# A change to a kernel

A Trainium2 kernel in Tile. Each change is traced through the code before it is run; then its result is given, and at the end why.

## The inputs

From the reference program:

~~~python
D_MODEL = 1024
BATCH = 1
SEQ = 256
DEPTH = 2
GRID_W = 64
CTX_LEN = 256
N_HEADS = 8
Q_LORA = 256
KV_LORA = 128
QK_NOPE = 64
QK_ROPE = 32
V_HEAD = 64
ATT_WIDTH = N_HEADS * V_HEAD
ATT_SCALE = (QK_NOPE + QK_ROPE) ** -0.5
ROPE_BASE = 10000.0
Q_BLOCK = 128
FOURIER_WIDTH = 256
POOL_WINDOWS = (2, 4, 8, 16)
POOL_GROUP = 64
POOL_WIDTH = POOL_GROUP * len(POOL_WINDOWS)
N_BRANCH = 3
IN_WIDTH = Q_LORA + KV_LORA + QK_ROPE + FOURIER_WIDTH + POOL_WIDTH + N_BRANCH * D_MODEL
SPLITS = (Q_LORA, Q_LORA + KV_LORA, Q_LORA + KV_LORA + QK_ROPE,
          Q_LORA + KV_LORA + QK_ROPE + FOURIER_WIDTH,
          Q_LORA + KV_LORA + QK_ROPE + FOURIER_WIDTH + POOL_WIDTH)
PEER_HEADS = 8
N_KEYS = 128
N_EXPERTS = N_KEYS * N_KEYS
PEER_QDIM = 256
PEER_TOPK = 16
TOKEN_BLOCK = 128
EPS = 1e-6
kernel_name = "hybrid_mla_fnet_pool_peer_dit"
_drawn_inputs = setup_inputs
def setup_inputs(seed: int = 0) -> dict:
    key = jax.random.key(seed)
    ks = jax.random.split(key, 25)
    D = D_MODEL
    def n(k, shape, s):
        return jax.random.normal(k, shape, jnp.float32) * s
    return {
        "x": n(ks[0], (BATCH, SEQ, D), 1.0),
        "c": n(ks[1], (BATCH, D), 1.0),
        "ctx": n(ks[2], (BATCH, CTX_LEN, D), 1.0),
        "c_ctx": n(ks[3], (D,), 1.0),
        "w_mod": n(ks[4], (DEPTH, D, 6 * D), 0.5 * D ** -0.5),
        "b_mod": n(ks[5], (DEPTH, 6 * D), 0.01),
        "norm1_g": 1.0 + n(ks[6], (DEPTH, D), 0.02),
        "norm2_g": 1.0 + n(ks[7], (DEPTH, D), 0.02),
        "w_in": n(ks[8], (DEPTH, D, IN_WIDTH), D ** -0.5),
        "b_gate": n(ks[9], (DEPTH, N_BRANCH * D), 0.01),
        "q_norm_g": 1.0 + n(ks[10], (DEPTH, Q_LORA), 0.02),
        "w_uq": n(ks[11], (DEPTH, Q_LORA, N_HEADS * (QK_NOPE + QK_ROPE)), Q_LORA ** -0.5),
        "kv_norm_g": 1.0 + n(ks[12], (DEPTH, KV_LORA), 0.02),
        "w_ukv": n(ks[13], (DEPTH, KV_LORA, N_HEADS * (QK_NOPE + V_HEAD)), KV_LORA ** -0.5),
        "w_oa": n(ks[14], (DEPTH, ATT_WIDTH, D), ATT_WIDTH ** -0.5),
        "w_ob": n(ks[15], (DEPTH, FOURIER_WIDTH, D), FOURIER_WIDTH ** -0.5),
        "w_grp": n(ks[16], (DEPTH, len(POOL_WINDOWS), POOL_GROUP, POOL_GROUP), POOL_GROUP ** -0.5),
        "pool_scale": 1.0 + n(ks[17], (DEPTH, POOL_WIDTH), 0.02),
        "w_oc": n(ks[18], (DEPTH, POOL_WIDTH, D), POOL_WIDTH ** -0.5),
        "w_out": n(ks[19], (DEPTH, D, D), D ** -0.5),
        "w_pq": n(ks[20], (DEPTH, D, PEER_HEADS * PEER_QDIM), D ** -0.5),
        "peer_keys": n(ks[21], (DEPTH, PEER_HEADS, 2, N_KEYS, PEER_QDIM // 2), (PEER_QDIM // 2) ** -0.5),
        "peer_down": n(ks[22], (DEPTH, N_EXPERTS, D), D ** -0.5),
        "peer_up": n(ks[23], (DEPTH, N_EXPERTS, D), PEER_HEADS ** -0.5),
        "final_g": 1.0 + n(ks[24], (D,), 0.02),
    }
def setup_inputs(seed=0):
    import zlib
    import numpy as np
    out = dict(_drawn_inputs(seed))
    spreads = {}
    factors = {'ctx': 3.859,
     'b_mod': 3.771,
     'norm1_g': 6.151,
     'norm2_g': 34.944,
     'b_gate': 8.0,
     'q_norm_g': 8.0,
     'kv_norm_g': 8.0,
     'pool_scale': 8.0,
     'final_g': 8.174}
    for name, (base, spread) in spreads.items():
        noise = np.random.default_rng([zlib.crc32(name.encode()), seed]).standard_normal(out[name].shape)
        drawn = base * np.exp(spread * noise) if base else spread * noise
        out[name] = __import__('jax').numpy.asarray(drawn.astype(out[name].dtype))
    for name, factor in factors.items():
        out[name] = (out[name] * factor).astype(out[name].dtype)
    return out
~~~

## The kernel

This version passes the check below. Parts that the changes do not touch are left out, as marked.

~~~python
import math
from contextlib import ExitStack
from itertools import repeat, zip_longest
import numpy as np
import concourse.bass as bass
import concourse.tile as tile
from concourse import mybir
F32 = mybir.dt.float32
F32R = mybir.dt.float32r
BF = mybir.dt.bfloat16
U32 = mybir.dt.uint32
I32 = mybir.dt.int32
AF = mybir.ActivationFunctionType
OP = mybir.AluOpType
AX = mybir.AxisListType
D = 1024
T = 256
TT = 2 * T
NH = 8
SCALE = 96 ** -0.5
EPS = 1e-6
NEG = -3.0e38
WINDOWS = (2, 4, 8, 16)
CB = 4
NB = 128 // CB
TG = 16
EARLY0, EARLY1 = 48, 56
ROWS_O, ROWS_A, ROWS_S, ROWS_N = 1, 0.6, 0.3, 1.25
SC0, SC1, R0, R1 = 0.5, 0.5, (0.36, 0.26, 0.22), (0.53, 0.4, 0.32)
LD_FX, LD_O, LD_R0, LD_R1, LD_M0, LD_M1 = 0, 3, 0, 0, 3, 4
FILL = (0, 3, 6)
PARTS = ((1, 3), (2, 5), (4,))
F11, F12, F10, F02 = (0, 2, 5), (0, 10, 0), (1, 2, 4), (0, 1, 2)
LD_S = -3
START = (9, 1, 5, 1, 2, 5)
NS = 128
ND = TT - NS
class Net:
    def __init__(self, nc, tc, ctx, h):
        self.nc, self.tc, self.h = nc, tc, h
        ec = ctx.enter_context
        self.c = ec(tc.tile_pool(name="const", bufs=1))
        self.w = ec(tc.tile_pool(name="weights", bufs=3))
        self.f = ec(tc.tile_pool(name="work", bufs=2))
        self.k = ec(tc.tile_pool(name="route", bufs=2))
        self.ps = ec(tc.tile_pool(name="psum", bufs=2, space=bass.MemoryType.PSUM))
        self.dr = ec(tc.tile_pool(name="dram", bufs=1, space=bass.MemoryType.DRAM))
        self.mods, self.AB = {}, {}
        self.nsplit, self.ldve = 0, 3
        self.rowgen = iter(())
    def acc(self, shape):
        return self.ps.tile(shape, F32, name="acc", tag="acc", bufs=6)
    def mm(self, shape):
        return self.ps.tile(shape, F32, name="mm", tag="mm", bufs=2)
    def f1(self, shape, dt=F32):
        return self.f.tile(shape, dt, name="f1", tag="f1", bufs=6)
    def f2(self, shape, dt=F32):
        return self.f.tile(shape, dt, name="f2", tag="f2", bufs=15)
    def f8(self, shape, dt=F32):
        return self.f.tile(shape, dt, name="f8", tag="f8", bufs=5)
    def wraw(self, src, shape):
        r = self.f2(shape)
        self.nc.sync.dma_start(r, src)
        return r
    def wpart(self, src, shape):
        nc = self.nc
        r = self.w.tile(shape, F32, name="raw", tag="raw", bufs=6)
        nc.sync.dma_start(r, src)
        H = self.w.tile(shape, F32R, name="wh", tag="wh", bufs=6)
        L = self.w.tile(shape, F32R, name="wl", tag="wl", bufs=6)
        nc.scalar.copy(H, r)
        self.nsplit += 1
        v = self.ldve
        on_dve = self.nsplit % v == 0 if v > 0 else v < 0 and self.nsplit % -v != 0
        eng = nc.vector if on_dve else nc.gpsimd
        ins = eng.tensor_sub(L, r, H.bitcast(F32))
        if eng is nc.gpsimd:
            self.last = ins.ins
        return H, L
    def wsplit(self, src, shape):
        n = shape[1] // 2
        return [self.wpart(src[:, i * n:(i + 1) * n], [128, n] + shape[2:]) for i in range(2)]
    def mm3(self, out, wH, wL, xH, xL, first, last):
        t = self.nc.tensor
        t.matmul(out, lhsT=wH, rhs=xH, start=first, stop=False)
        t.matmul(out, lhsT=wL, rhs=xH, start=False, stop=False)
        t.matmul(out, lhsT=wH, rhs=xL, start=False, stop=last)
    def mmk(self, out, W, xH, xL, k0, k1):
        for k in range(k0, k1):
            H, L = W[k // 4]
            self.mm3(out, H[:, k % 4, :], L[:, k % 4, :], xH(k), xL(k), k == k0, k == k1 - 1)
    def setup(self):
        nc, c, h = self.nc, self.c, self.h
        def ld(name, shape):
            t = c.tile(shape, F32, name=name)
            nc.sync.dma_start(t, h[name])
            return t
        self.cv = ld("cv", [128, 8, 2])
        self.bmod = ld("bmod", [128, 2, 6, 8])
        self.hH = c.tile([128, 8, TT], F32R, name="hH")
        self.hL = c.tile([128, 8, TT], F32R, name="hL")
        self.ckvn = c.tile([128, TT], F32, name="ckvn")
        self.kr = c.tile([128, TT], F32, name="kr")
        z = c.tile([128, 8, 4], F32, name="z")
        sg = c.tile([128, 8, 2], F32, name="sg")
        nc.scalar.activation(sg, self.cv, AF.Sigmoid)
        nc.vector.tensor_mul(z[:, :, 0:2], sg, self.cv)
        sh = c.tile([128, 8, 2], F32R, name="sh")
        nc.vector.tensor_copy(sh, z[:, :, 0:2])
        nc.vector.tensor_sub(z[:, :, 2:4], z[:, :, 0:2], sh.bitcast(F32))
        self.sc4 = c.tile([128, 8, 4], F32, name="sc4")
        nc.vector.tensor_copy(self.sc4, z)
        self.sel = ld("sel", [4, 2])
        for l in range(2):
            self.mods[l] = c.tile([128, 6, 8, 2], F32, name=f"mods{l}")
            for w in (1, 2):
                self.AB[l, w] = c.tile([128, 8, 2], F32, name=f"ab{l}{w}")
    def setup1(self):
        nc, c, h = self.nc, self.c, self.h
        self.xT = c.tile([128, 8, TT], F32, name="xT")
        nc.sync.dma_start(self.xT[:, :, 0:T], h["xt"][:, :, 0:T])
        self.ones = c.tile([128, 128], F32, name="ones")
        nc.vector.memset(self.ones, 1.0)
        self.g1 = c.tile([128, 2, 8], F32, name="g1")
        nc.sync.dma_start(self.g1, h["g1"])
        self.ident = c.tile([128, 128], F32, name="ident")
        nc.sync.dma_start(self.ident, h["ident"])
    def setup2(self):
        nc, c, h = self.nc, self.c, self.h
        def ld(name, shape):
            t = c.tile(shape, F32, name=name)
            nc.sync.dma_start(t, h[name])
            return t
        self.g2 = ld("g2", [128, 2, 8])
        self.qg = ld("qg", [128, 2, 2])
        self.kg = ld("kg", [128, 2])
        self.bg = ld("bg", [128, 2, 24])
        self.hbg = c.tile([128, 2, 24], F32, name="hbg")
        nc.vector.tensor_scalar(self.hbg, self.bg, 0.5, None, op0=OP.mult)
        self.pscale = ld("pscale", [128, 2, 2])
        self.dup = ld("dup", [128, 128])
        self.tab = ld("tab", [128, TT])
        nc.sync.dma_start(self.xT[:, :, T:TT], h["xt"][:, :, T:TT])
        it = self.f2([128, 128, 4])
        nc.sync.dma_start(it, h["iota4"])
        self.iota4 = c.tile([128, 128, 4], BF, name="iota4b")
        nc.vector.tensor_copy(self.iota4, it)
        self.iota16 = c.tile([128, 16], BF, name="iota16b")
        nc.vector.tensor_copy(self.iota16, it[:, 0:16, 0])
    def mod_steps(self, l, *parts):
        nc, late = self.nc, None
        for part in parts:
            sc = [self.f2([128, 4, 128], F32R) for _ in range(2)]
            for i in range(2):
                nc.vector.memset(sc[i].bitcast(F32), 0.0)
                nc.vector.tensor_copy(sc[i][:, :, 0:4], self.sc4[:, 4 * i:4 * i + 4, :])
            yield
            for q in range(2):
                p = self.acc([128, 512])
                c0 = part * D + q * 512
                for k in range(8):
                    H, L = self.wpart(self.h["wmod"][l, k * 128:(k + 1) * 128, c0:c0 + 512], [128, 512])
                    x = sc[k // 4][:, k % 4, :]
                    nc.tensor.matmul(p, lhsT=x, rhs=H, start=(k == 0), stop=False)
                    nc.tensor.matmul(p, lhsT=x, rhs=L, start=False, stop=(k == 7))
                    if k == 3 and late:
                        self.mod_out(l, *late)
                    if k % 2 and k < 7:
                        yield
                m4 = self.f2([4, 512])
                nc.scalar.copy(m4, p[0:4, :])
                late = part, q, m4
                yield
        self.mod_out(l, *late)
    def mod_out(self, l, part, q, m4):
        nc = self.nc
        mp = self.mm([128, 4, 2])
        for n in range(4):
            nc.tensor.matmul(mp[:, n, :], lhsT=m4[:, n * 128:(n + 1) * 128], rhs=self.sel, start=True, stop=True)
        ns = slice(4 * q, 4 * q + 4)
        nc.vector.tensor_tensor(self.mods[l][:, part, ns], mp,
                                self.bmod[:, l, part, ns].unsqueeze(2).to_broadcast([128, 4, 2]), op=OP.add)
        if q and part in (1, 4):
            g = self.g1 if part == 1 else self.g2
            nc.vector.scalar_tensor_tensor(self.AB[l, 1 if part == 1 else 2], self.mods[l][:, part], 1.0,
                                           g[:, l, :].unsqueeze(2).to_broadcast([128, 8, 2]),
                                           op0=OP.add, op1=OP.mult)
    def rstd(self, sq, n):
        nc = self.nc
        ss = self.mm([128, 2])
        for t in range(2):
            for i, x in enumerate(sq):
                nc.tensor.matmul(ss[:, t:t + 1], lhsT=x[:, t * 128:(t + 1) * 128], rhs=self.ones[:, 0:1],
                                 start=(i == 0), stop=(i == len(sq) - 1))
        w = self.k.tile([128, 3, 2], F32, name="rs", tag="rs", bufs=2)
        v, r = w[:, 0], w[:, 1]
        nc.vector.tensor_scalar(v, ss, 1.0 / n, EPS, op0=OP.mult, op1=OP.add)
        self.newton(v, r, w[:, 2])
        dg = self.f1([128, 2, 128])
        for t in range(2):
            nc.vector.tensor_scalar(dg[:, t, :], self.ident, r[:, t:t + 1], None, op0=OP.mult)
        return dg
    def newton(self, v, r, t):
        nc = self.nc
        nc.vector.tensor_scalar(r.bitcast(I32), v.bitcast(I32), -0.5, float(0x5F3759DF), op0=OP.mult, op1=OP.add)
        for _ in range(3):
            nc.vector.scalar_tensor_tensor(t, r, -0.5, r, op0=OP.mult, op1=OP.mult)
            nc.vector.tensor_mul(t, t, v)
            nc.vector.scalar_tensor_tensor(r, t, 1.5, r, op0=OP.add, op1=OP.mult)
    def bcast(self, dg):
        nc = self.nc
        q = self.mm([128, T])
        for t in range(2):
            nc.tensor.matmul(q[:, t * 128:(t + 1) * 128], lhsT=self.ones, rhs=dg[:, t, :], start=True, stop=True)
        return q
    def xnorm(self, s, fill=iter(()), few=0, pre=0):
# ... lines 217 to 219 left out
        for k2 in range(4):
            sq = self.f2([128, 2, T])
            for k in range(2):
                nc.scalar.activation(sq[:, k, :], self.xT[:, 2 * k2 + k, ts], AF.Square)
# ... lines 224 to 228 left out
    def norm(self, l, which, s, fill=iter(()), few=(0, 0, 0)):
        return self.modulate(l, which, s, self.unit(s, fill, few[1], few[0]), fill, few[2])
    def unit(self, s, fill=iter(()), few=0, pre=0):
        ts = slice(s * T, (s + 1) * T)
        r = self.xnorm(s, fill, few, pre)
        out = []
        for k2 in range(4):
            t = self.f2([128, 2, T])
            self.nc.vector.tensor_mul(t, self.xT[:, 2 * k2:2 * k2 + 2, ts], r.unsqueeze(1).to_broadcast([128, 2, T]))
            out.append(t)
        return out
    def modulate(self, l, which, s, xs, fill=iter(()), few=0):
        nc = self.nc
        ts = slice(s * T, (s + 1) * T)
        A, B = self.AB[l, which], self.mods[l][:, 0 if which == 1 else 3]
        for k2, t in enumerate(xs):
            ks = slice(2 * k2, 2 * k2 + 2)
            for k in range(2):
                n = 2 * k2 + k
                nc.vector.tensor_scalar(t[:, k, :], t[:, k, :], A[:, n, s:s + 1], B[:, n, s:s + 1],
                                        op0=OP.mult, op1=OP.add)
            nc.scalar.copy(self.hH[:, ks, ts], t)
            eng = nc.gpsimd if k2 else nc.vector
            eng.tensor_sub(self.hL[:, ks, ts], t, self.hH[:, ks, ts].bitcast(F32))
        steps(fill, few)
        return xs
    def rows_in(self, hs):
        nc = self.nc
        self.hot = self.f8([128, 2, D])
        for k2, t in enumerate(hs):
            q = self.mm([128, 2, 128])
            for k in range(2):
                nc.tensor.transpose(q[:, k, :], t[:, k, 0:NS], self.ident)
            nc.scalar.copy(self.hot[:, 0, 256 * k2:256 * k2 + 256], q.rearrange("p a b -> p (a b)"))
    def zchunk(self, l, n, s, out):
        ts = slice(s * T, (s + 1) * T)
        W = self.wsplit(self.h["winc"][l, n], [128, 8, 128])
        self.mmk(out, W, lambda k: self.hH[:, k, ts], lambda k: self.hL[:, k, ts], 0, 8)
    def keys_values(self, l, s):
# ... lines 268 to 270 left out
        self.zchunk(l, 2, s, p)
        raw = self.f1([128, T])
        nc.scalar.copy(raw, p)
        sq = self.f1([128, T])
        nc.scalar.activation(sq, p, AF.Square)
        dg = self.rstd([sq], 128)
# ... lines 277 to 279 left out
        r = self.bcast(dg)
        nc.vector.scalar_tensor_tensor(self.ckvn[:, ts], raw, self.kg[:, l:l + 1], r, op0=OP.mult, op1=OP.mult)
        raw = self.f1([128, T])
        nc.vector.tensor_mul(raw, p, self.tab[:, ts])
        p = self.mm([128, T])
        nc.tensor.matmul(p, lhsT=self.dup, rhs=raw, start=True, stop=True)
        nc.scalar.copy(self.kr[:, ts], p)
    def latents(self, l, s, out):
        nc = self.nc
        cq, sq = self.f2([128, 2, T]), self.f2([128, 2, T])
        for n in range(2):
            p = self.acc([128, T])
# ... lines 292 to 298 left out
        for n in range(2):
            nc.vector.scalar_tensor_tensor(cq[:, n, :], cq[:, n, :], self.qg[:, l, n:n + 1], r,
                                           op0=OP.mult, op1=OP.mult)
        out.append(cq)
    def mixed(self, l, s):
        nc, h = self.nc, self.h
        dft = [self.wraw(h["dft"][:, t], [128, 512]) for t in range(2)]
        wv = self.wraw(h["wuv"][l], [128, 512])
        zp = [self.acc([128, 512]) for _ in range(2)]
        for k2 in range(4):
            W = self.wsplit(h["winz"][l, k2], [128, 2, 512])
            for i in range(2):
                k, (H, L) = 2 * k2 + i, W[i]
                for t in range(2):
                    a = slice(s * T + t * 128, s * T + (t + 1) * 128)
                    m = nc.tensor.matmul
                    m(zp[t], lhsT=self.hH[:, k, a], rhs=H[:, 0], start=(k == 0), stop=False)
                    m(zp[t], lhsT=self.hH[:, k, a], rhs=L[:, 0], start=False, stop=False)
# ... lines 317 to 321 left out
    def front(self, l, s, cq, mix, extra, fill=iter(()), few=(0, 0, 0)):
# ... lines 323 to 325 left out
        TK = nkt * 128
        yoH, yoL = self.f8([128, 8, T], F32R), self.f8([128, 8, T], F32R)
        ga, gy = self.f8([128, 8, T]), self.f8([128, 8, T])
        def put(i, p, scale=None):
            if scale is None:
                nc.scalar.copy(yoH[:, i, :], p)
                nc.vector.tensor_sub(yoL[:, i, :], p, yoH[:, i, :].bitcast(F32))
            else:
                nc.scalar.activation(yoH[:, i, :], p, AF.Copy, scale=scale)
                nc.vector.scalar_tensor_tensor(yoL[:, i, :], p, scale, yoH[:, i, :].bitcast(F32),
                                               op0=OP.mult, op1=OP.subtract)
        zz, dft, wv = mix
# ... lines 338 to 360 left out
        dfc = [self.wraw(h["dfc"][:, i], [128, 2, 256]) for i in range(2)]
# ... lines 362 to 373 left out
        def gate(b, n):
            p = self.acc([128, T])
            self.zchunk(l, 4 + 8 * b + n, s, p)
            gt = self.f1([128, T]) if b else ga[:, n, :]
            nc.scalar.activation(gt, p, AF.Tanh, bias=self.hbg[:, l, 8 * b + n:8 * b + n + 1], scale=0.5)
            return gt
        for hd in range(NH):
# ... lines 381 to 385 left out
            for i in range(2):
                nc.tensor.matmul(p, lhsT=wq[:, i, hd % 2, :], rhs=cq[:, i, :], start=(i == 0), stop=(i == 1))
            Q = self.f1([128, T])
            nc.vector.tensor_mul(Q, p, self.tab[:, ts])
            p = self.mm([128, TK])
            nc.tensor.matmul(p, lhsT=wk[:, hd % 4, :], rhs=self.ckvn[:, :TK], start=True, stop=True)
            K = self.f2([128, TK])
            nc.vector.tensor_add(K, p, self.kr[:, :TK])
            g = [gate(0, hd)]
            next(extra, None)
            P = self.f.tile([128, 2, TK], F32, name="gx", tag="gx", bufs=3)
            sums = []
            for q in range(2):
                st = self.k.tile([128, 4], F32, name="st", tag="st", bufs=6)
                p = self.acc([128, TK])
                nc.tensor.matmul(p, lhsT=Q[:, q * 128:(q + 1) * 128], rhs=K, start=True, stop=True)
                nc.vector.reduce_max(st[:, 0:1], p, axis=AX.X)
                nc.vector.tensor_scalar(st[:, 1:2], st[:, 0:1], -SCALE, None, op0=OP.mult)
                nc.scalar.activation(P[:, q, :], p, AF.Exp, bias=st[:, 1:2], scale=SCALE, accum_out=st[:, 2:3])
                nc.vector.reciprocal(st[:, 3:4], st[:, 2:3])
# ... lines 406 to 409 left out
            PT = []
            for q in range(2):
                pt = self.f2([128, nkt, 128])
                p = self.acc([128, nkt, 128])
                for t in range(nkt):
                    nc.tensor.transpose(p[:, t, :], P[:, q, t * 128:(t + 1) * 128], self.ident)
                if q == 0:
                    nc.vector.tensor_copy(pt, p)
                else:
                    nc.scalar.copy(pt, p)
                PT.append(pt)
# ... lines 421 to 423 left out
            if hd % 2 == 0:
                at = self.f1([128, 2, 128])
            ap = self.acc([128, 2, 64])
            for q in range(2):
                for t in range(nkt):
                    nc.tensor.matmul(ap[:, q, :], lhsT=PT[q][:, t, :], rhs=v[t][:, hd * 64:(hd + 1) * 64],
                                     start=(t == 0), stop=(t == nkt - 1))
            for q in range(2):
                nc.vector.tensor_scalar(at[:, q, 64 * (hd % 2):64 * (hd % 2) + 64], ap[:, q, :], sums[q][:, 3:4], None,
                                        op0=OP.mult)
            W = self.wpart(h["wo"][l, hd][:, 4:8], [128, 4, 128])
            for b in range(2):
                p = self.mm([128, T])
                self.mmk(p, [None, W], lambda k: yoH[:, k, :], lambda k: yoL[:, k, :], 4 + 2 * b, 6 + 2 * b)
                nc.vector.scalar_tensor_tensor(g[1 + b], g[1 + b], 1.0, p, op0=OP.add, op1=OP.mult)
            nc.vector.tensor_add(gy[:, hd, :], g[1], g[2])
            if hd % 2:
                p = self.mm([128, T])
                for q in range(2):
                    nc.tensor.transpose(p[:, q * 128:(q + 1) * 128], at[:, q, :], self.ident)
                put(hd // 2, p)
            next(extra, None)
        old, self.ldve = self.ldve, LD_O
        mg = []
        for n in range(8):
            W = self.wpart(h["wo"][l, n][:, 0:4], [128, 4, 128])
            p = self.mm([128, T])
            self.mmk(p, [W], lambda k: yoH[:, k, :], lambda k: yoL[:, k, :], 0, 4)
            y, m = self.f1([128, T]), self.f2([128, 2, T], F32R)
            nc.vector.scalar_tensor_tensor(y, ga[:, n, :], 1.0, p, op0=OP.add, op1=OP.mult)
            nc.vector.tensor_add(y, y, gy[:, n, :])
            nc.scalar.activation(m[:, 0, :], y, AF.Copy, scale=0.5)
            nc.vector.scalar_tensor_tensor(m[:, 1, :], y, 0.5, m[:, 0, :].bitcast(F32), op0=OP.mult,
                                           op1=OP.subtract)
            mg.append(m)
            steps(self.rowgen, 1)
        drain(extra)
        for n in range(8):
            W = self.wsplit(h["wout"][l, n], [128, 8, 128])
            p = self.acc([128, T])
            self.mmk(p, W, lambda k: mg[k][:, 0, :], lambda k: mg[k][:, 1, :], 0, 8)
            nc.vector.scalar_tensor_tensor(self.xT[:, n, ts], p, self.mods[l][:, 2, n, s:s + 1],
                                           self.xT[:, n, ts], op0=OP.mult, op1=OP.add)
            steps(self.rowgen, ROWS_O)
        self.ldve = old
        return self.norm(l, 2, s, fill, few)
    def scores(self, l, s, S, extra=iter(())):
        nc, h = self.nc, self.h
        ts = slice(s * T, (s + 1) * T)
        sv = [self.k.tile([128, 16, 16], F32, name="sv", tag="sv", bufs=2) for _ in range(2)]
        si = [self.k.tile([128, 16, 16], U32, name="si", tag="si", bufs=2) for _ in range(2)]
        S += zip(sv, si)
        late = None
        for n in range(17):
            if n < 16:
                if n % 4 == 0:
                    keys = self.f2([128, 4, 128])
                    nc.sync.dma_start(keys, h["keys"][l, n // 4])
                W = self.wsplit(h["wpq"][l, n], [128, 8, 128])
                z = self.mm([128, T])
                self.mmk(z, W, lambda k: self.hH[:, k, ts], lambda k: self.hL[:, k, ts], 0, 8)
                q = self.f1([128, T])
                nc.scalar.copy(q, z)
                next(extra, None)
            if late:
# ... lines 489 to 491 left out
                for t in range(2):
                    nc.tensor.matmul(p[t][:, m % 4, :], lhsT=ql[:, t * 128:(t + 1) * 128], rhs=kl[:, m % 4, :],
                                     start=True, stop=True)
                if m % 4 == 3:
                    for t in range(2):
                        sc = self.f2([128, 4, 128])
                        nc.scalar.copy(sc, p[t])
                        for i in range(4):
                            scr = self.k.tile([128, 128], F32, name="scr1", tag="scr1", bufs=1)
                            drain(self.top16(sv[t][:, m - 3 + i, :], si[t][:, m - 3 + i, :], sc[:, i, :], scr))
            late = (n, q, keys)
    def top16(self, vals, idx, src, scr):
        v = self.nc.vector
        v.max(vals[:, 0:8], src)
        v.max_index(idx[:, 0:8], vals[:, 0:8], src)
        v.match_replace(scr, vals[:, 0:8], src, NEG)
        yield
        v.max(vals[:, 8:16], scr)
        v.max_index(idx[:, 8:16], vals[:, 8:16], scr)
    def topk(self, sv, si, out):
        nc, kp = self.nc, self.k
        ts = kp.tile([128, 8, 16], F32, name="tsc", bufs=1)
        pos = kp.tile([128, 128], U32, name="pos", bufs=1)
        for hd in range(NH):
            cd = self.f1([128, 16, 16])
            nc.vector.tensor_tensor(cd, sv[:, 2 * hd, :].unsqueeze(2).to_broadcast([128, 16, 16]),
                                    sv[:, 2 * hd + 1, :].unsqueeze(1).to_broadcast([128, 16, 16]), op=OP.add)
            scr = self.f1([128, 256])
            yield from self.top16(ts[:, hd, :], pos[:, hd * 16:(hd + 1) * 16], cd.rearrange("p a b -> p (a b)"), scr)
            yield
        sb = kp.tile([128, 16, 16], BF, name="sb", bufs=1)
        nc.vector.tensor_copy(sb, si)
        g = kp.tile([128, 8, 16], F32, name="gate", bufs=1)
        sm = kp.tile([128, 8, 2], F32, name="gsum", bufs=1)
        nc.vector.tensor_sub(g, ts, ts[:, :, 0:1].to_broadcast([128, 8, 16]))
        nc.scalar.activation(g, g, AF.Exp)
        nc.vector.reduce_sum(sm[:, :, 0], g, axis=AX.X)
        nc.vector.reciprocal(sm[:, :, 1], sm[:, :, 0])
        nc.vector.tensor_mul(g, g, sm[:, :, 1:2].to_broadcast([128, 8, 16]))
        pu = kp.tile([128, 2, 128], U32, name="pu", bufs=1)
        nc.vector.tensor_scalar(pu[:, 0, :], pos, 4, None, op0=OP.logical_shift_right)
        nc.vector.tensor_scalar(pu[:, 1, :], pos, 15, None, op0=OP.bitwise_and)
        pb = kp.tile([128, 2, 128], BF, name="pb", bufs=1)
        nc.vector.tensor_copy(pb, pu)
        ij = kp.tile([128, 2, 128], F32, name="ij", bufs=1)
        for w in range(2):
            for h2 in range(4):
                ks = slice(32 * h2, 32 * h2 + 32)
                oh = self.f1([128, 32, 16], BF)
                nc.vector.tensor_tensor(oh, self.iota16.unsqueeze(1).to_broadcast([128, 32, 16]),
                                        pb[:, w, ks].unsqueeze(2).to_broadcast([128, 32, 16]), op=OP.is_equal)
                o4 = oh.rearrange("p (h k) a -> p h k a", h=2)
                nc.vector.tensor_tensor(o4, o4, sb[:, 4 * h2 + w:4 * h2 + 4:2, :].unsqueeze(2).to_broadcast(
                    [128, 2, 16, 16]), op=OP.mult)
                nc.vector.reduce_sum(ij[:, w, ks], oh, axis=AX.X)
                yield
        out += [ij, g]
    def spread(self, ij, g):
        nc, kp = self.nc, self.k
        p = self.acc([128, 4, 128])
        nc.tensor.transpose(p[:, 0, :], ij[:, 0, :], self.ident)
        nc.tensor.transpose(p[:, 1, :], ij[:, 1, :], self.ident)
        nc.tensor.transpose(p[:, 2, :], g.rearrange("p h k -> p (h k)"), self.ident)
        ijT = kp.tile([128, 2, 128], BF, name="ijT", bufs=2)
        nc.vector.tensor_copy(ijT, p[:, 0:2, :])
        gT = kp.tile([128, 3, 128], BF, name="gT", bufs=1)
        gr = kp.tile([128, 128], F32, name="gr", bufs=1)
        nc.vector.tensor_copy(gT[:, 0, :], p[:, 2, :])
        nc.vector.tensor_sub(gr, p[:, 2, :], gT[:, 0, :])
        nc.vector.tensor_copy(gT[:, 1, :], gr)
        nc.vector.tensor_sub(gr, gr, gT[:, 1, :])
        nc.vector.tensor_copy(gT[:, 2, :], gr)
        return ijT, gT
    def gates(self, G, tg0, spread):
        nc, kp = self.nc, self.k
        ijT, gT = spread
        for t16 in range(128 // TG):
            stg = self.f8([128, 128, TG])
            for t4 in range(TG // 4):
                t0 = t16 * TG + t4 * 4
                e = self.f2([128, 2, 128, 4], BF)
                nc.vector.tensor_tensor(e, self.iota4.unsqueeze(1).to_broadcast([128, 2, 128, 4]),
                                        ijT[:, :, t0:t0 + 4].unsqueeze(2).to_broadcast([128, 2, 128, 4]),
                                        op=OP.is_equal)
                a = kp.tile([128, 3, 128, 4], BF, name="a", bufs=2)
                nc.vector.tensor_tensor(a, e[:, 0].unsqueeze(1).to_broadcast([128, 3, 128, 4]),
                                        gT[:, :, t0:t0 + 4].unsqueeze(2).to_broadcast([128, 3, 128, 4]),
                                        op=OP.mult)
                p = self.acc([128, 4, 128])
                for t in range(4):
                    for x in range(3):
                        nc.tensor.matmul(p[:, t, :], lhsT=e[:, 1, :, t], rhs=a[:, x, :, t],
                                         start=(x == 0), stop=(x == 2))
                nc.scalar.copy(stg[:, :, t4 * 4:t4 * 4 + 4], p.rearrange("p t i -> p i t"))
                if t4 < TG // 4 - 1:
                    yield
            nc.sync.dma_start(G[:, :, tg0 + t16].rearrange("b j i t -> j b i t"),
                              stg.rearrange("j (b i) t -> j b i t", i=8))
            yield
    def picks(self, ij, g):
        nc, kp = self.nc, self.k
        e = kp.tile([128, 128], I32, name="eidx", bufs=1)
        nc.vector.scalar_tensor_tensor(e, ij[:, 0, :], 128.0, ij[:, 1, :], op0=OP.mult, op1=OP.add)
        gs = kp.tile([128, 128], F32, name="gs", bufs=1)
        nc.vector.tensor_copy(gs, g.rearrange("p h k -> p (h k)"))
        return e, gs
    def rows(self, l, e, gs):
        nc, kp = self.nc, self.k
        hot = self.hot
        av = kp.tile([128, 128], F32, name="av", bufs=1)
        nc.vector.memset(hot[:, 1, :], 0.0)
        units = []
        for g in range(17):
            for k in range(8 * g, 8 * g + 8):
                units += [(0, k)] * (g < 16) + [(1, k - 8)] * (g > 0)
        def gather(up, k):
            r = self.f.tile([128, D], F32, name="gx", tag="gx", bufs=3)
            with self.tc.issue_after(self.last):
                nc.gpsimd.indirect_dma_start(out=r, out_offset=None, in_=self.h["up"][0] if up else self.h["down0"],
                                             in_offset=bass.IndirectOffsetOnAxis(ap=e[:, k:k + 1], axis=0))
            return r
        r = gather(*units[0])
        for n, (up, k) in enumerate(units):
            yield
            nxt = gather(*units[n + 1]) if n < 255 else None
            if not up:
                nc.vector.tensor_tensor_reduce(r, r, hot[:, 0, :], op0=OP.mult, op1=OP.add, scale=1.0, scalar=0.0,
                                               accum_out=av[:, k:k + 1])
            else:
                if k % 8 == 0:
                    a = av[:, k:k + 8]
                    nc.scalar.activation(a, a, AF.Gelu_apprx_tanh)
                    nc.vector.tensor_mul(a, a, gs[:, k:k + 8])
                nc.vector.scalar_tensor_tensor(hot[:, 1, :], r, av[:, k:k + 1], hot[:, 1, :], op0=OP.mult, op1=OP.add)
            r = nxt
    def rows_out(self, l):
        nc = self.nc
        for n in range(8):
            q = self.mm([128, NS])
            nc.tensor.transpose(q, self.hot[:, 1, n * 128:(n + 1) * 128], self.ident)
            nc.vector.scalar_tensor_tensor(self.xT[:, n, 0:NS], q, self.mods[l][:, 5, n, 0:1],
                                           self.xT[:, n, 0:NS], op0=OP.mult, op1=OP.add)
    def down(self, l, i, t0, n):
        nc = self.nc
        W = self.wsplit(self.h["downT"][l, i], [128, 8, 128])
        p = self.mm([128, n])
        self.mmk(p, W, lambda k: self.hH[:, k, t0:t0 + n], lambda k: self.hL[:, k, t0:t0 + n], 0, 8)
        a = self.f.tile([128, n], F32, name="ge", tag="ge", bufs=3)
        nc.scalar.activation(a, p, AF.Gelu_apprx_tanh)
        return a
    def early(self, l, E, t0, n):
        for i in range(E.shape[0]):
            self.nc.sync.dma_start(E[i], self.down(l, i, t0, n))
            yield
    def hidden(self, l, E, i, t0, n):
        if i >= E.shape[0]:
            return self.down(l, i, t0, n)
        a = self.f.tile([128, n], F32, name="ge", tag="ge", bufs=3)
        self.nc.sync.dma_start(a, E[i])
        return a
    def act(self, a, Gt, c, n):
        nc = self.nc
        x = a
        x3 = x.rearrange("p (g t) -> p g t", t=TG)
        for g0, Gg in Gt:
            y = x3[:, g0:g0 + Gg.shape[1], :]
            nc.vector.tensor_mul(y, y, Gg[:, :, c, :])
        H, L = self.f2([128, n], F32R), self.f2([128, n], F32R)
        nc.scalar.copy(H, x)
        nc.vector.tensor_sub(L, x, H.bitcast(F32))
        return H, L
    def gload(self, G, i, n):
        out = []
        for g0 in range(0, n // TG, 16):
            g1 = min(g0 + 16, n // TG)
            Gt = self.f8([128, g1 - g0, 8, TG])
            self.nc.sync.dma_start(Gt, G[i // 8][:, g0:g1])
            out.append((g0, Gt))
        return out
    def experts_both(self, l, G, E, extra, rows, tail):
        nc = self.nc
        ups = self.h["up"]
        done = [0]
        pace = paced(rows, lambda: ROWS_S if done[0] * CB + CB < E.shape[0] else ROWS_N)
        def downs(b, c0, c1, acts, Gt):
            for c in range(c0, c1):
                a = self.hidden(l, E, b * CB + c, NS, ND)
                acts.append(self.act(a, Gt, (b * CB + c) % 8, ND))
                next(pace, None)
        def part(p, Ws, acts, c, d):
            (H, L), (aH, aL), ds = Ws[c], acts[c], slice(d * 128, (d + 1) * 128)
            self.mm3(p[d], H[:, 0, ds], L[:, 0, ds], aH, aL, c == 0, c == CB - 1)
# ... lines 684 to 686 left out
        for b in range(NB):
# ... lines 688 to 690 left out
            for half in range(2):
# ... lines 692 to 702 left out
                for d in range(4):
# ... lines 704 to 707 left out
                    for s in (1, 0):
                        ts = slice(max(s * T, NS), (s + 1) * T)
                        ds = slice(ts.start - NS, ts.stop - NS)
                        nc.vector.scalar_tensor_tensor(self.xT[:, n, ts], p[d][:, ds],
                                                       self.mods[l][:, 5, n, s:s + 1], self.xT[:, n, ts],
                                                       op0=OP.mult, op1=OP.add)
                if b + 1 < NB:
                    downs(b + 1, half * CB // 2, (half + 1) * CB // 2, nxt, Gt)
                next(extra, None)
            acts = nxt
    def experts_one(self, l, G, E, s, tail):
# ... lines 719 to 722 left out
        def dn(i):
            if i % 8 == 0:
                acts["G"] = self.gload(G, i, T)
            acts[i] = self.act(self.hidden(l, E, i, s * T, T), acts["G"], i % 8, T)
# ... lines 727 to 729 left out
        for i in range(128):
            W = self.wsplit(self.h["up"][l, i * 128:(i + 1) * 128, :].rearrange("p (q n) -> p q n", q=2),
                            [128, 2, 512])
            aH, aL = acts.pop(i)
            for t in range(2):
                a = slice(t * 128, (t + 1) * 128)
                for half in range(2):
                    (H, L), m = W[half], nc.tensor.matmul
                    m(p[t][half], lhsT=aH[:, a], rhs=H[:, 0], start=(i == 0), stop=False)
                    m(p[t][half], lhsT=aH[:, a], rhs=L[:, 0], start=False, stop=False)
# ... lines 740 to 766 left out
    def final(self, l, p, rows):
        nc = self.nc
        xr, mg = rows
        w = self.k.tile([128, 4, 2], F32, name="fin", tag="fin", bufs=1)
        for t in range(2):
            o = self.f8([128, 2, 512])
            for half in range(2):
                hs = slice(half * 512, half * 512 + 512)
                nc.vector.tensor_mul(o[:, half], p[t][half], mg[:, 0, hs])
                eng = nc.vector if half else nc.gpsimd
                eng.tensor_add(o[:, half], o[:, half], xr[:, t, hs])
                sq = self.f2([128, 512])
                nc.scalar.activation(sq, o[:, half], AF.Square, accum_out=w[:, half, t:t + 1])
            v, r, u = (w[:, i, t:t + 1] for i in (2, 3, 0))
            nc.vector.tensor_tensor(v, w[:, 0, t:t + 1], w[:, 1, t:t + 1], op=OP.add)
            nc.vector.tensor_scalar(v, v, 1.0 / D, EPS, op0=OP.mult, op1=OP.add)
            self.newton(v, r, u)
            for half in range(2):
                hs = slice(half * 512, half * 512 + 512)
                nc.vector.scalar_tensor_tensor(o[:, half], o[:, half], r, mg[:, 1, hs], op0=OP.mult, op1=OP.mult)
                nc.sync.dma_start(self.h["out"][t, :, hs], o[:, half])
    def run(self):
        self.setup()
        G0 = self.dr.tile([16, 128, ND // TG, 8, TG], F32, name="G0")
        G1 = self.dr.tile([16, 128, T // TG, 8, TG], F32, name="G1")
        E0 = self.dr.tile([EARLY0, 128, ND], F32, name="E0")
        E1 = self.dr.tile([EARLY1, 128, T], F32, name="E1")
# ... lines 794 to 853 left out
    def early_routes(self, S, spread, pick):
        r1, r0 = [], []
        yield from self.topk(*S[1], r1)
        spread += self.spread(*r1)
        yield
        yield from self.topk(*S[0], r0)
        pick += self.picks(*r0)
        self.rowgen = self.rows(0, *pick)
    def routes(self, S, G, tg, fill, rates):
        r0, r1 = [], []
        drain(weave(self.topk(*S[0], r0), fill, rates[0]))
        steps(fill, 1)
        g0 = self.gates(G, tg, self.spread(*r0))
        both = (x for pair in zip_longest(chunks(g0, 2), self.topk(*S[1], r1)) for x in pair)
        drain(weave(both, fill, rates[1]))
        steps(fill, 1)
        drain(weave(self.gates(G, tg + 8, self.spread(*r1)), fill, rates[2]))
def drain(gen):
    for _ in gen:
        pass
def steps(gen, n):
    for _ in range(n):
        next(gen, None)
def chunks(gen, n):
    while True:
        for _ in range(n):
            try:
                next(gen)
            except StopIteration:
                return
        yield
def paced(gen, rate):
    a = 0.0
    while True:
        a += rate()
        while a >= 1:
            next(gen, None)
            a -= 1
        yield
def weave(gen, fill, rate):
    a = 0.0
    for _ in gen:
        yield
        a += rate
        while a >= 1:
            next(fill, None)
            a -= 1
            yield
def build(nc, tc, h):
    with ExitStack() as ctx:
        Net(nc, tc, ctx, h).run()
def _chunks(w, cols):
    l, d, _ = w.shape
    return np.ascontiguousarray(w[:, :, cols].reshape(l, d // 128, 128, -1, 128).transpose(0, 3, 2, 1, 4))
def _percol(v):
    v = v.reshape(v.shape[:-1] + (-1, 128))
    return np.ascontiguousarray(np.moveaxis(v, -1, 0))
def _constants():
    f = np.float32
    t = np.arange(T)
    ang = 2.0 * np.pi * ((t[:, None] * t[None, :]) % T) / T
    cs, sn = np.cos(ang), np.sin(ang)
    dft = np.concatenate([cs, sn], 1).reshape(2, 128, 512).transpose(1, 0, 2)
    dfc = np.stack([cs / 256.0, -sn / 256.0], 1).reshape(2, 128, 2, 256).transpose(1, 0, 2, 3)
    poolw = np.zeros((4, T, T))
    for g, w in enumerate(WINDOWS):
        for q in range(T):
            lo, hi = max(q - w // 2, 0), min(max(q - w // 2 + w, 0), T)
            poolw[g, lo:hi, q] = 1.0 / (hi - lo)
            poolw[g, q, q] -= 1.0
    poolw = poolw.reshape(2, 2, 2, 128, T).transpose(0, 3, 2, 1, 4)
    inv = (f(10000.0) ** (-np.arange(0, 16, 2, dtype=f) / f(16))).astype(f)
    ar = (t // 64).astype(f)[None, :] * inv[:, None]
    ac = (t % 64).astype(f)[None, :] * inv[:, None]
    tab = np.ones((128, TT))
    tab[96:, :T] = 0.0
    for o, a in ((0, ar), (16, ac)):
        a = a.astype(np.float64)
        tab[64 + o:72 + o, T:] = np.cos(a)
        tab[72 + o:80 + o, T:] = np.cos(a)
        tab[96 + o:104 + o, T:] = -np.sin(a)
        tab[104 + o:112 + o, T:] = np.sin(a)
    dup = np.zeros((128, 128))
    for r in range(64):
        for q in (64 + r % 32, 96 + r % 32):
            dup[q, 64 + r] = 1.0
    sel = np.array([[1, 0], [0, 1], [1, 0], [0, 1]])
    iota4 = np.broadcast_to(np.arange(128)[None, :, None], (128, 128, 4))
    c = dict(dft=dft, dfc=dfc, poolw=poolw, tab=tab, dup=dup, sel=sel, iota4=iota4, ident=np.eye(128))
    return {k: np.ascontiguousarray(v.astype(f)) for k, v in c.items()}
_SWAP = np.concatenate([np.arange(8, 16), np.arange(0, 8), np.arange(24, 32), np.arange(16, 24)])
def layout(x, c, ctx, c_ctx, w_mod, b_mod, norm1_g, norm2_g, w_in, b_gate, q_norm_g, w_uq, kv_norm_g, w_ukv,
           w_oa, w_ob, w_grp, pool_scale, w_oc, w_out, w_pq, peer_keys, peer_down, peer_up, final_g):
    a = dict(_constants())
    xt = np.concatenate([ctx[0].T, x[0].T], 1)
    a["xt"] = np.ascontiguousarray(xt.reshape(8, 128, TT).transpose(1, 0, 2))
    a["cv"] = np.ascontiguousarray(np.stack([c_ctx, c[0]], 1).reshape(8, 128, 2).transpose(1, 0, 2))
    a["wmod"] = w_mod
    a["bmod"] = np.ascontiguousarray(b_mod.reshape(2, 6, 8, 128).transpose(3, 0, 1, 2))
    a["g1"], a["g2"] = _percol(norm1_g), _percol(norm2_g)
    a["fg"] = np.broadcast_to(final_g, (128, D))
    a["qg"], a["bg"], a["pscale"] = _percol(q_norm_g), _percol(b_gate), _percol(pool_scale)
    a["kg"] = np.ascontiguousarray(kv_norm_g.T)
    pad = np.zeros((2, D, 64), w_in.dtype)
    kr = w_in[:, :, 384:416]
    win = np.concatenate([w_in[:, :, :384], pad, kr, kr[:, :, _SWAP], w_in[:, :, 928:]], 2)
    a["winc"] = _chunks(win, slice(None))
    a["winz"] = np.ascontiguousarray(w_in[:, :, 416:928].reshape(2, 4, 2, 128, 512).transpose(0, 1, 3, 2, 4))
    uq = w_uq.reshape(2, 256, NH, 96)
    uq = np.concatenate([uq, uq[..., 64:][..., _SWAP]], 3)
    a["wuq"] = np.ascontiguousarray(uq.reshape(2, 2, 128, 4, 2, 128).transpose(0, 3, 2, 1, 4, 5))
    kv = w_ukv.reshape(2, 128, NH, 128)
    uk = np.zeros_like(kv)
    uk[..., :64] = kv[..., :64]
    a["wuk"] = uk
    a["wuv"] = np.ascontiguousarray(kv[..., 64:].reshape(2, 128, 512))
    a["wo"] = _chunks(np.concatenate([w_oa, w_ob, w_oc], 1), slice(None))
    a["wout"], a["wpq"] = _chunks(w_out, slice(None)), _chunks(w_pq, slice(None))
    grp = np.zeros((2, 128, 2, 128), w_grp.dtype)
    for g in range(4):
        r = slice(64 * (g % 2), 64 * (g % 2) + 64)
        grp[:, r, g // 2, r] = w_grp[:, g]
    a["grp"] = grp
    a["keys"] = np.ascontiguousarray(
        peer_keys.reshape(2, 4, 4, 128, 128).transpose(0, 1, 4, 2, 3))
    a["downT"] = np.ascontiguousarray(
        peer_down.reshape(2, 128, 128, 8, 128).transpose(0, 1, 4, 3, 2))
    a["up"] = peer_up
    a["down0"] = peer_down[0]
    return {k: np.ascontiguousarray(v) for k, v in a.items()}
def kernel(**inputs):
# ... lines 985 to 990 left out
    for n, v in ins.items():
        arrays[f"in_{n}"] = v
        h[n] = nc.dram_tensor(f"in_{n}", v.shape, mybir.dt.from_np(v.dtype), kind="ExternalInput").ap()
    h["out"] = nc.dram_tensor("out_0", (2, 128, D), F32, kind="ExternalOutput").ap()
# ... lines 995 to 1000 left out
~~~

## The check

Each version is built for the chip and then run in the instruction-level simulator with its race detector on. The run must end, and the outputs must be finite and agree with the reference within bounds. A version can fail by a data race, a semaphore race, a deadlock, NaN or inf, wrong values, a read of memory that it has not written, or a refusal by the build. The simulator fills memory that was never written with NaN and refuses most reads of bytes that still belong to an earlier tile. Tile gives a tile its slot at its first write; tiles of one tag take their slots in the order in which the code first writes them, while other ready work may be reordered; a deadlock over slots is found when the kernel is built.

## Change 1, to the kernel above

~~~diff
--- before.py
+++ after.py
@@ -141,12 +141,12 @@
         self.dup = ld("dup", [128, 128])
         self.tab = ld("tab", [128, TT])
         nc.sync.dma_start(self.xT[:, :, T:TT], h["xt"][:, :, T:TT])
-        it = self.f2([128, 128, 4])
-        nc.sync.dma_start(it, h["iota4"])
-        self.iota4 = c.tile([128, 128, 4], BF, name="iota4b")
-        nc.vector.tensor_copy(self.iota4, it)
+        it = self.f1([128, 128])
+        nc.sync.dma_start(it, h["iota"])
+        self.iota = c.tile([128, 64, 2], BF, name="iotab")
+        nc.vector.tensor_copy(self.iota.rearrange("p a b -> p (a b)"), it)
         self.iota16 = c.tile([128, 16], BF, name="iota16b")
-        nc.vector.tensor_copy(self.iota16, it[:, 0:16, 0])
+        nc.vector.tensor_copy(self.iota16, it[:, 0:16])
     def mod_steps(self, l, *parts):
         nc, late = self.nc, None
         for part in parts:
@@ -552,15 +552,20 @@
         nc.tensor.transpose(p[:, 0, :], ij[:, 0, :], self.ident)
         nc.tensor.transpose(p[:, 1, :], ij[:, 1, :], self.ident)
         nc.tensor.transpose(p[:, 2, :], g.rearrange("p h k -> p (h k)"), self.ident)
-        ijT = kp.tile([128, 2, 128], BF, name="ijT", bufs=2)
-        nc.vector.tensor_copy(ijT, p[:, 0:2, :])
-        gT = kp.tile([128, 3, 128], BF, name="gT", bufs=1)
+        ijT = kp.tile([128, 32, 8, 2], BF, name="ijT", bufs=2)
+        gT = kp.tile([128, 32, 12, 2], BF, name="gT", bufs=1)
         gr = kp.tile([128, 128], F32, name="gr", bufs=1)
-        nc.vector.tensor_copy(gT[:, 0, :], p[:, 2, :])
-        nc.vector.tensor_sub(gr, p[:, 2, :], gT[:, 0, :])
-        nc.vector.tensor_copy(gT[:, 1, :], gr)
-        nc.vector.tensor_sub(gr, gr, gT[:, 1, :])
-        nc.vector.tensor_copy(gT[:, 2, :], gr)
+        def twice(out, src):
+            for d in range(2):
+                nc.vector.tensor_copy(out[:, :, :, d], src.rearrange("p (g t) -> p g t", t=4))
+        for w in range(2):
+            twice(ijT[:, :, 4 * w:4 * w + 4, :], p[:, w, :])
+        twice(gT[:, :, 0:4, :], p[:, 2, :])
+        for x in range(2):
+            src = gr if x else p[:, 2, :]
+            nc.vector.tensor_sub(gr.rearrange("p (g t) -> p g t", t=4),
+                                 src.rearrange("p (g t) -> p g t", t=4), gT[:, :, 4 * x:4 * x + 4, 0])
+            twice(gT[:, :, 4 * x + 4:4 * x + 8, :], gr)
         return ijT, gT
     def gates(self, G, tg0, spread):
         nc, kp = self.nc, self.k
@@ -569,18 +574,19 @@
             stg = self.f8([128, 128, TG])
             for t4 in range(TG // 4):
                 t0 = t16 * TG + t4 * 4
-                e = self.f2([128, 2, 128, 4], BF)
-                nc.vector.tensor_tensor(e, self.iota4.unsqueeze(1).to_broadcast([128, 2, 128, 4]),
-                                        ijT[:, :, t0:t0 + 4].unsqueeze(2).to_broadcast([128, 2, 128, 4]),
+                e = self.f2([128, 8, 64, 2], BF)
+                nc.vector.tensor_tensor(e, self.iota.unsqueeze(1).to_broadcast([128, 8, 64, 2]),
+                                        ijT[:, t0 // 4].unsqueeze(2).to_broadcast([128, 8, 64, 2]),
                                         op=OP.is_equal)
-                a = kp.tile([128, 3, 128, 4], BF, name="a", bufs=2)
-                nc.vector.tensor_tensor(a, e[:, 0].unsqueeze(1).to_broadcast([128, 3, 128, 4]),
-                                        gT[:, :, t0:t0 + 4].unsqueeze(2).to_broadcast([128, 3, 128, 4]),
-                                        op=OP.mult)
+                a = kp.tile([128, 3, 4, 64, 2], BF, name="a", bufs=2)
+                nc.vector.tensor_tensor(a, e[:, 0:4].unsqueeze(1).to_broadcast([128, 3, 4, 64, 2]),
+                                        gT[:, t0 // 4].rearrange("p (x t) d -> p x t d", x=3).unsqueeze(3).to_broadcast(
+                                            [128, 3, 4, 64, 2]), op=OP.mult)
                 p = self.acc([128, 4, 128])
                 for t in range(4):
                     for x in range(3):
-                        nc.tensor.matmul(p[:, t, :], lhsT=e[:, 1, :, t], rhs=a[:, x, :, t],
+                        nc.tensor.matmul(p[:, t, :], lhsT=e[:, 4 + t].rearrange("p a b -> p (a b)"),
+                                         rhs=a[:, x, t].rearrange("p a b -> p (a b)"),
                                          start=(x == 0), stop=(x == 2))
                 nc.scalar.copy(stg[:, :, t4 * 4:t4 * 4 + 4], p.rearrange("p t i -> p i t"))
                 if t4 < TG // 4 - 1:
@@ -938,8 +944,8 @@
         for q in (64 + r % 32, 96 + r % 32):
             dup[q, 64 + r] = 1.0
     sel = np.array([[1, 0], [0, 1], [1, 0], [0, 1]])
-    iota4 = np.broadcast_to(np.arange(128)[None, :, None], (128, 128, 4))
-    c = dict(dft=dft, dfc=dfc, poolw=poolw, tab=tab, dup=dup, sel=sel, iota4=iota4, ident=np.eye(128))
+    iota = np.broadcast_to(np.arange(128)[None, :], (128, 128))
+    c = dict(dft=dft, dfc=dfc, poolw=poolw, tab=tab, dup=dup, sel=sel, iota=iota, ident=np.eye(128))
     return {k: np.ascontiguousarray(v.astype(f)) for k, v in c.items()}
 _SWAP = np.concatenate([np.arange(8, 16), np.arange(0, 8), np.arange(24, 32), np.arange(16, 24)])
 def layout(x, c, ctx, c_ctx, w_mod, b_mod, norm1_g, norm2_g, w_in, b_gate, q_norm_g, w_uq, kv_norm_g, w_ukv,
~~~

### Trace

1. The diff, hunk by hunk.
   - `setup2`: `it` moves from tag f2 (`[128,128,4]` F32) to tag f1 (`[128,128]` F32) and loads `h["iota"]`. Const tile `iota4b` `[128,128,4]` BF becomes `iotab` `[128,64,2]` BF. `iota16` reads `it[:, 0:16]`.
   - `spread`: `ijT` becomes `[128,32,8,2]` BF (bufs 2), `gT` becomes `[128,32,12,2]` BF (bufs 1), and `gr` is unchanged. A helper `twice` writes each value at d=0 and d=1.
   - `gates`: `e` (f2) becomes `[128,8,64,2]`, `a` becomes `[128,3,4,64,2]`, and the two tensor_tensor ops and both matmul operands are re-indexed.
   - `_constants`: key `iota4` becomes `iota`, shape (128,128).

2. Names. Who provides `h["iota"]`? `_constants` returns it, `layout` starts with `a = dict(_constants())`, and `kernel` runs `for n, v in ins.items()` with `h[n] = nc.dram_tensor(...)`. Part of `kernel` is left out, but the other constants take the same path. No printed line still names `iota4`. `np.ascontiguousarray(v.astype(f))` turns the broadcast into a full 128x128 F32 array, matching `it`.

3. Iota bytes. `self.iota.rearrange("p a b -> p (a b)")` is 128 contiguous elements and receives 0..127, all exact in BF. So iota[a,b] = 2a+b. `iota16` gets 0..15, where before it took `it[:, 0:16, 0]`, the same values. Every byte of both tiles is written before a reader exists.

4. `it` in f1: can the slot wait lock up? It needs one of 6 slots of 1024 B (the tile is 512 B). Earlier f1 tiles, such as `dg` in `rstd`, are released by readers that precede `setup2` in the code, and `it` itself is released by two vector copies that need nothing but its DMA. Nothing between its allocation and its release asks for another f1 tile. The call order in `run` is left out, but the printed lines hold no cycle, and f2 has one tile fewer.

5. `spread`, first half. For w=0, `out = ijT[:, :, 0:4, :]`, and `out[:, :, :, d]` is `[128,32,4]` with steps 16 and 2. The source `p[:, 0, :]` viewed as (g t) has shape `[128,32,4]`. Token 4g+t lands at ijT[g, t, d]. For w=1 it lands at ijT[g, 4+t, d]. The four copies fill indices 0..7 for both d: all 512 elements. Each reads one PSUM tensor and writes SBUF, legal on VectorE.

6. `spread`, second half. `twice(gT[:, :, 0:4, :], p[:, 2, :])` stores BF(g).
   - x=0: gr = p[:,2] - gT[:, :, 0:4, 0], then `twice` fills 4:8 with BF(gr).
   - x=1: src is gr, so gr = gr - gT[:, :, 4:8, 0] in place with identical input and output addresses, then 8:12 is filled.

   This is the old three-term residual split. All 12 rows and both d are written. Is `gr` read before its first write? At x=0 `src` is `p[:, 2, :]`, and the slice 0:4 was written by the preceding `twice`. Same-engine read-after-write is not safe without a semaphore by the Trainium skill's VectorE page; Tile supplies these waits from its access tracking, and the strided views name the same tiles.

7. `e`. Output is `[128,8,64,2]`. First input is iota with step 0 over 8. Second is `ijT[:, t0 // 4]`, `[128,8,2]`, with step 0 over 64. First trip t0=0 takes group 0; middle trip t16=4, t4=0 gives t0=64, group 16; last t16=7, t4=3 gives t0=124, group 31, the last of 32. e[r, a, b] = (2a+b == index of row r), rows 0..3 for i of tokens t0..t0+3 and rows 4..7 for j. Both copies d=b carry the same index, so both parities compare correctly. Three free dims, as before.

8. `a` values. `e[:, 0:4].unsqueeze(1)` is `[128,1,4,64,2]`, broadcast to 3. `gT[:, t0 // 4]` is `[128,12,2]`; split as (x t) with x=3 it gives t=4, and row 4x+t is term x of token t, agreeing with step 6. After `unsqueeze(3)` the shape is `[128,3,4,1,2]`, broadcast over 64. So a[x,t,key] = onehot_i(t) * term x.

9. Are four free dims legal for this instruction? The Trainium skill's page on VectorE scalar operands lists `s3s3d3_tt` as three 3-D patterns. The written shape has four free dims. The strides are: output 3x4x64x2 contiguous, one run of 1536; first input (3, step 0) over a run of 512; second input x step 8, t step 2, which is (12, step 2), (64, step 0), (2, step 1). Each fits in three dims once adjacent dims with compatible steps are joined, at most 3. The layout of `gT`, with x and t adjacent inside a token group, makes that joining possible. No printed passing compute instruction has four free dims, so joining by the builder is not shown here. This remains the main doubt, for a refusal.

10. Matmuls. `lhsT=e[:, 4 + t]` flattened is 128 contiguous BF for j; `rhs=a[:, x, t]` is 128 contiguous BF for i. The output p[:, t, :] is [j, i], the same orientation as before, so `"p t i -> p i t"` into `stg` remains right. Four groups share one PSUM bank. Each group finishes x=0..2 before the next group's `start=True` clears bits, and cleared bits leave the data, as the Trainium skill's PSUM page states. The unused columns of p in `spread` (row 3) are still not read.

11. Slots. `gT` bufs 1: the second `spread` in `routes` follows the drain of the first `gates` and waits for its readers to finish; `ijT` keeps 2. `e` is 8*128*2 = 2048 B, the f2 slot size as before; `a` stays 3072 B. Apart from `it`, which moves from f2 to f1, no tag changes how many tiles are live.

12. Space, in bytes per partition, from printed tiles.
   - Work: f1 6144, f2 30720, f8 40960, gx 12288, ge 4608 = 94720.
   - Weights: 18*2048 = 36864.
   - Const before: hH, hL, xT 49152; ckvn, kr, tab 6144; ones, ident, dup 1536; small tiles about 2528; iota4b 1024 = 60384.
   - Route before: sv, si 4096; scr1, tsc, pos, sb, gate 2560; gsum 64; pu, pb, ij 2560; ijT 1024; gT 768; gr 512; a 6144; eidx, gs, av 1536; st, rs, fin 288 = 19552.

   The sum is 211520. The change adds 1024 (ijT) and 768 (gT) and removes 768 (iota), giving 212544. The limit of about 208 KiB is 212992, so 448 remain. Does an unseen tag break it? Left-out parts (`token_rows`, parts of `scores`, `run`) could hold more tiles; the printed sum fits, narrowly.

13. Weighing. Values, coverage and ordering hold, and the arithmetic reproduces the old results exactly. Two doubts remain, both build refusals: the four-dim view in `a`, and the 448-byte margin. The riskiest new access is the `a` multiply, closed by `gT[:, t0 // 4].rearrange("p (x t) d -> p x t d", x=3)`, whose x and t steps join into one dim of 12. The forecast is that the version passes, with a refusal by the build as the likeliest alternative.

Verdict before the run: it passes the check (chance of passing: 75 in 100).

### Result

The version passed the check. It also gave the right result on a Trainium2 chip.

## Why change 1 passed

A near version was refused by the build:

~~~text
ValueError: Not enough space for pool "route" with 22.84375 kb per partition, max_allocated=0 in MemoryType.SB. There was 21.125 kb per partition left
  Pool allocated at kernel.py:45
  line 1002, in kernel: build(nc, tc, h)
  line 909, in build: with ExitStack() as ctx:
~~~

From that version to this one:

~~~diff
--- before.py
+++ after.py
@@ -554,6 +554,6 @@
         nc.tensor.transpose(p[:, 2, :], g.rearrange("p h k -> p (h k)"), self.ident)
         ijT = kp.tile([128, 32, 8, 2], BF, name="ijT", bufs=2)
-        gT = kp.tile([128, 32, 12, 2], BF, name="gT", bufs=2)
-        gr = kp.tile([128, 2, 128], F32, name="gr", bufs=1)
+        gT = kp.tile([128, 32, 12, 2], BF, name="gT", bufs=1)
+        gr = kp.tile([128, 128], F32, name="gr", bufs=1)
         def twice(out, src):
             for d in range(2):
@@ -563,8 +563,8 @@
         twice(gT[:, :, 0:4, :], p[:, 2, :])
         for x in range(2):
-            src = gr[:, 0, :] if x else p[:, 2, :]
-            nc.vector.tensor_sub(gr[:, x, :].rearrange("p (g t) -> p g t", t=4),
+            src = gr if x else p[:, 2, :]
+            nc.vector.tensor_sub(gr.rearrange("p (g t) -> p g t", t=4),
                                  src.rearrange("p (g t) -> p g t", t=4), gT[:, :, 4 * x:4 * x + 4, 0])
-            twice(gT[:, :, 4 * x + 4:4 * x + 8, :], gr[:, x, :])
+            twice(gT[:, :, 4 * x + 4:4 * x + 8, :], gr)
         return ijT, gT
     def gates(self, G, tg0, spread):
~~~

The place where it could most easily have broken is space in pool `route`. The change doubles `ijT` (two slots of 1024 B instead of 512 B) and `gT` (one slot of 1536 B instead of 768 B).

The deciding rule comes from the message: the pool must fit in what is left, 21.125 KiB or 21632 B. The near version asked for 22.84375 KiB, 23392 B, 1760 B too much. It differs by `gT` with `bufs=2` (1536 B more) and `gr` as `[128, 2, 128]` (512 B more), 2048 B together. Removing them leaves 21344 B, which fits with 288 B over. Neither saving alone suffices: one slot for `gT` gives 21856 B, the smaller `gr` alone 22880 B (neither run). Shrinking the iota tile from 1024 to 256 B matters too: with those 768 B still taken, 20864 B would be left (not run).

The smaller buffers keep the values right. `gr` is overwritten in place at the same addresses, after `twice(gT[:, :, 4 * x + 4:4 * x + 8, :], gr)` has read it at x=0; Tile orders the accesses. The second `spread` in `routes` waits for the single `gT` slot until the first `gates` has read it; that generator is drained before.

The trace in hindsight. Step 12 decided it: its pool sum after the change, 19552 + 1024 + 768 = 21344 B, equals the message's 23392 minus 2048.

One false number there: "so 448 remain". The message gives 21632 - 21344 = 288 B. The other three pools sum to 191200 B as printed, so 160 B are outside the trace's account, from unprinted tiles or a limit below 212992; no run says which.

The pass settles step 12's question about left-out tiles, which rested on unprinted parts, and step 9's doubt about the four free dims of the `a` multiply: the build accepts it and the chip result is right. Step 6's in-place residual and step 11's slot reasoning hold.

To carry over. When a change enlarges tiles in a nearly full SBUF, add up each pool in bytes with slot counts and padding, and check that any buffer shrunk to fit is read by all its users before it is overwritten.
